# A change to a kernel

A Trainium2 kernel in raw Bass. Each change is traced through the code before it is run; then its result is given, and at the end why.

## The inputs

From the reference program:

~~~python
D_MODEL = 1024
BATCH = 1
SEQ = 256
DEPTH = 2
HEAD_DIM = 64
BRANCH_WIDTH = D_MODEL // 2
MIX_WIDTH = 2 * BRANCH_WIDTH
IN_WIDTH = 4 * MIX_WIDTH
N_HEADS_A = BRANCH_WIDTH // (2 * HEAD_DIM)
N_HEADS_B = BRANCH_WIDTH // HEAD_DIM
N_HEADS_C = BRANCH_WIDTH // HEAD_DIM
N_HEADS_D = BRANCH_WIDTH // HEAD_DIM
DIL_PAIRS = ((128, 1), (512, 4), (2048, 16))
MOBA_BLOCK = 256
MOBA_TOPK = 3
MOBA_CHUNK = 32
Q_BLOCK = 128
N_EVEN = (DEPTH + 1) // 2
N_ODD = DEPTH // 2
EPS = 1e-6
NEG_INF = -1e30
kernel_name = 'hybrid_diff_dilated_moba_stickbreak'
_drawn_inputs = setup_inputs
def setup_inputs(seed: int = 0) -> dict:
    key = jax.random.key(seed)
    ks = jax.random.split(key, 15)
    f32 = jnp.float32
    def nrm(k, shape, sd):
        return jax.random.normal(k, shape, f32) * sd
    return {
        'x': nrm(ks[0], (BATCH, SEQ, D_MODEL), 1.0),
        'c': nrm(ks[1], (BATCH, D_MODEL), 1.0),
        'norm_w': 1.0 + nrm(ks[2], (DEPTH, D_MODEL), 0.02),
        'w_mod': nrm(ks[3], (DEPTH, D_MODEL, 3 * D_MODEL), 0.5 * D_MODEL ** -0.5),
        'b_mod': nrm(ks[4], (DEPTH, 3 * D_MODEL), 0.02),
        'w_in': nrm(ks[5], (DEPTH, D_MODEL, IN_WIDTH), D_MODEL ** -0.5),
        'w_out': nrm(ks[6], (DEPTH, MIX_WIDTH, D_MODEL), MIX_WIDTH ** -0.5),
        'a_q_norm': 1.0 + nrm(ks[7], (N_EVEN, HEAD_DIM), 0.02),
        'a_k_norm': 1.0 + nrm(ks[8], (N_EVEN, HEAD_DIM), 0.02),
        'a_lambda': nrm(ks[9], (N_EVEN, 4, HEAD_DIM), 0.1),
        'a_subln': 1.0 + nrm(ks[10], (N_EVEN, 2 * HEAD_DIM), 0.02),
        'b_q_norm': 1.0 + nrm(ks[11], (N_EVEN, HEAD_DIM), 0.02),
        'b_k_norm': 1.0 + nrm(ks[12], (N_EVEN, HEAD_DIM), 0.02),
        'c_q_norm': 1.0 + nrm(ks[13], (N_ODD, HEAD_DIM), 0.02),
        'c_k_norm': 1.0 + nrm(ks[14], (N_ODD, HEAD_DIM), 0.02),
    }
def setup_inputs(seed=0):
    import zlib
    import numpy as np
    out = dict(_drawn_inputs(seed))
    spreads = {}
    factors = {'norm_w': 8.0,
     'b_mod': 3.503,
     'a_q_norm': 8.0,
     'a_k_norm': 8.0,
     'a_lambda': 8.0,
     'a_subln': 8.0,
     'b_q_norm': 8.0,
     'b_k_norm': 8.0,
     'c_q_norm': 8.0,
     'c_k_norm': 8.0}
    for name, (base, spread) in spreads.items():
        noise = np.random.default_rng([zlib.crc32(name.encode()), seed]).standard_normal(out[name].shape)
        drawn = base * np.exp(spread * noise) if base else spread * noise
        out[name] = __import__('jax').numpy.asarray(drawn.astype(out[name].dtype))
    for name, factor in factors.items():
        out[name] = (out[name] * factor).astype(out[name].dtype)
    return out
~~~

## The kernel

This version passes the check below. Parts that the changes do not touch are left out, as marked.

~~~python
import math
from contextlib import ExitStack
import concourse.bass as bass
from concourse import mybir
F32 = mybir.dt.float32
F32R = mybir.dt.float32r
BF16 = mybir.dt.bfloat16
ALU = mybir.AluOpType
ACT = mybir.ActivationFunctionType
AX = mybir.AxisListType
P = 128
D = 1024
S = 256
LAYERS = 2
KB = D // P
HD = 64
# ... lines 17 to 20 left out
CH = 512
RAW = 10
PIECES = 6
MAPW = 384
K1, Q1, V1, K2, Q2, V2, G1, G2, O0, O1 = range(10)
W_GROUP = (1, 0, 2, 5, 4, 6, 3, 7)
STEPS = 80
# ... lines 28 to 41 left out
FIRST, LAST = [], []
# ... lines 43 to 60 left out
    layer, h = divmod(n, PIECES_OF)
# ... lines 62 to 70 left out
FIRST_SPLITS = [n for n in range(len(FIRST)) if hi_at(n) < 0]
# ... lines 72 to 78 left out
def frees(layer, c, side):
    return FREED[freed_by_scalar(layer, c)].index((layer, c, side)) + 1
def before_in_bank(layer, c, side):
    was = [(la, cc) for la, cc, s in ((la, cc, s) for la in range(LAYERS) for cc in range(10) for s in (side,))
           if RING[la][cc] == RING[layer][c] and (la, cc) < (layer, c)]
    return (*was[-1], side) if was else None
TURN_QK = [{K1: (22, 23), Q1: (24, 25), K2: (36, 37), Q2: (43, 44)}, {K1: (10, 11), Q1: (18, 19)}]
PAIRS = 12
PAIR_AT = [27 + 4 * j for j in range(4)] + [46 + 4 * j for j in range(4)] + [STEPS + 21 + 4 * j for j in range(4)]
# ... lines 88 to 98 stand in the diff
    return [j for j in range(PAIRS) if PAIR_AT[j] + lag == STEPS * layer + g]
def group(j):
    return j // 4
def pv_lag(j):
    return 5 if group(j) == 0 else 6
def sticks_at(layer, g, lag=0):
    m, r = divmod(g - lag - STICK_AT, 2)
    return [m] if layer == 1 and r == 0 and 0 <= m < 8 else []
def turned_at(layer, g):
    out = [("qk", layer, c, s) for c, at in TURN_QK[layer].items() for s in range(2) if at[s] == g]
    out += [("subln", i) for i in range(2) if layer == 0 and SUBLN_AT[i] == g]
# ... lines 110 to 130 stand in the diff
    return sum(mixed_by_scalar(k) == mixed_by_scalar(key) for k in MIXED[:MIXED.index(key) + 1])
R_C, R_NORM, R_BMOD = 0, KB, KB + LAYERS * KB
R_QK = R_BMOD + LAYERS * 3 * KB
R_SUBLN = R_QK + 6
ROWS = R_SUBLN + 1
C_ID, C_TRI, C_NEG = (P * i for i in range(3))
# ... lines 137 to 139 left out
V_A, V_B, V_NW = 0, 2 * KB, 4 * KB
V_QK = 6 * KB
V_SUBLN = V_QK + 6
V_CACT = V_SUBLN + 1
V_TMP = V_CACT + KB
# ... lines 145 to 154 stand in the diff
        def bank(name):
            return ctx.enter_context(nc.psum_tensor(name, [P, 512], F32))
        def sem(name):
            return ctx.enter_context(nc.semaphore(name))
        raw = sb("raw", [P, RAW, 2, CH])
        w_hi = sb("w_hi", [P, PIECES, 2, CH], F32R)
        w_lo = sb("w_lo", [P, PIECES, 2, CH], F32R)
        hy_hi = sb("hy_hi", [P, KB + 4, S], F32R)
        hy_lo = sb("hy_lo", [P, KB + 4, S], F32R)
        xs = sb("xs", [P, 2, D])
# ... lines 165 to 167 left out
        val = sb("val", [P, 2, 2, CH])
        sq = sb("sq", [P, 2, CH])
        qn = sb("qn", [P, 2, CH])
        gt = sb("gt", [P, 2, CH])
        logits = sb("logits", [P, 2, MAPW])
# ... lines 173 to 179 stand in the diff
        exact = sb("exact", [P, 2, P], F32R)
        rows = sb("rows", [P, P])
# ... lines 182 to 188 stand in the diff
        n_ms = sb("n_ms", [P, 2, 16])
        n_y = sb("n_y", [P, 2, 16])
        n_t = sb("n_t", [P, 2, 16])
        x_ms = sb("x_ms", [P, 4])
        x_y = sb("x_y", [P, 2])
        x_t = sb("x_t", [P, 2])
        lam = logits[:, :, :].rearrange("p a b -> p (a b)")[:, 0:4 * HD].rearrange("p (i d) -> p i d", i=4)
        ident, tri, neg = (cst[:, o:o + P] for o in (C_ID, C_TRI, C_NEG))
        dist, causal, dilated = (cst[:, o:o + S] for o in (C_DIST, C_CAUSAL, C_DIL))
# ... lines 198 to 204 stand in the diff
        mixed = bank("mixed")
        sticks = score + [turned]
# ... lines 207 to 225 stand in the diff
        bias_a, bias_ok = sem("bias_a"), sem("bias_ok")
        score_ok, logit_ok, exp_ok, prob_ok = (sem(n) for n in ("score_ok", "logit_ok", "exp_ok", "prob_ok"))
        stick_ok, d_abs, d_exp, d_ln, d_sp, d_hi, sp_ok, d_tri, d_a = (
            sem(n) for n in ("stick_ok", "d_abs", "d_exp", "d_ln", "d_sp", "d_hi", "sp_ok", "d_tri", "d_a"))
        g_abs, g_exp, g_ln, g_sig, g_gate = (sem(n) for n in ("g_abs", "g_exp", "g_ln", "g_sig", "g_gate"))
# ... lines 231 to 241 stand in the diff
            return raw[:, place[key] % RAW, :, :]
        def wait_raw(eng, key):
            eng.wait_ge(raw_full[place[key] % RAW], 16 * (place[key] // RAW + 1))
        def wait_step(eng, at):
            eng.wait_ge(step_ok, at + 1)
        def wait_turned(eng, key):
            eng.wait_ge(turn_ok, TURNED.index(key) + 1)
        def wait_mixed(eng, key):
            eng.wait_ge(mix_ok, MIXED.index(key) + 1)
        block = ctx.enter_context(nc.Block())
        @block.sync
        def _(sp):
            sp.dma_start(rows[:, :], vectors).then_inc(vec_in, 16)
            sp.dma_start(cst[:, C_ID:C_ID + P], consts[:, C_ID:C_ID + P]).then_inc(id_in, 16)
            sp.dma_start(xs[:, :, :], x[0].rearrange("(t p) f -> p t f", p=P)).then_inc(x_in, 16)
            for i, key in enumerate(loads):
# ... lines 258 to 280 stand in the diff
                             xs[:, t, c * CH:(c + 1) * CH]).then_inc(stored, 16)
            sp.wait_ge(stored, 64)
        @block.scalar
        def _(act):
            act.preload_act_table_set("natural_log_exp_and_others")
            def rms_seed(ms, y0, t, ln_sem, seed_sem, seed2_sem, n):
                nc.scalar.activation(y0, ms, ACT.Ln, bias=v[:, V_EPS:V_EPS + 1]).then_inc(ln_sem, 1)
                act.wait_ge(ln_sem, n)
                nc.scalar.activation(y0, y0, ACT.Exp, scale=-0.5).then_inc(seed_sem, 1)
                act.wait_ge(seed_sem, n)
                nc.scalar.activation(t, y0, ACT.Square).then_inc(seed2_sem, 1)
            def split_hi(n):
                wait_raw(act, ("w", n))
                if n >= PIECES:
                    wait_step(act, LAST[n - PIECES])
                nc.scalar.activation(w_hi[:, n % PIECES, :, :], raw_tile(("w", n)), ACT.Copy).then_inc(hi_done, 1)
            def h_hi(n, blocks, ts):
                act.wait_ge(h_pre, n)
                nc.scalar.activation(hy_hi[:, blocks, ts], y[:, blocks, ts], ACT.Copy).then_inc(h_hi_ok, 1)
# ... lines 300 to 328 stand in the diff
            def take_turned(key):
                wait_turned(act, key)
                if key[0] == "qk":
# ... lines 332 to 335 left out
                    nc.scalar.activation(to[:, grp, :, s * P:(s + 1) * P],
                                         turned[:, :].rearrange("p (a s) -> p a s", a=4), ACT.Copy,
                                         scale=v[:, w_col:w_col + 1]).then_inc(turn_act, 1)
                elif key[0] == "subln":
                    i = key[1]
                    nc.scalar.activation(y[:, 2 * i:2 * i + 2, :], turned[:, :].rearrange("p (a s) -> p a s", a=2),
                                         ACT.Copy, scale=v[:, V_SUBLN:V_SUBLN + 1]).then_inc(turn_act, 1)
                elif key[0] == "probs":
                    _, j, o = key
                    if j >= 2:
# ... lines 346 to 353 stand in the diff
                    if group(j) == 0:
                        nc.scalar.activation(y_tok[:, j, :, :], mixed[:, 0:S].rearrange("p (t d) -> p t d", t=2),
                                             ACT.Copy).then_inc(mix_act, 1)
                    else:
                        blk = j if group(j) == 1 else j - 8
                        nc.scalar.activation(y[:, blk, :], mixed[:, 0:S], ACT.Copy).then_inc(mix_act, 1)
                elif key[0] == "stick":
                    wait_mixed(act, key)
                    nc.scalar.activation(y[:, 4 + key[1], :], mixed[:, 0:S], ACT.Copy).then_inc(mix_act, 1)
            def exp_map(j, o):
# ... lines 364 to 369 left out
                for tile, cs in enumerate((slice(0, P), slice(P, MAPW))):
                    i = nc.scalar.activation(probs[:, M % 4, cs], logits[:, M % 2, cs], ACT.Exp, scale=-1.0,
                                             bias=st[:, tile:tile + 1], accum_out=st[:, 2 + tile:3 + tile])
# ... lines 373 to 379 left out
            def take_tile(layer, c, s):
# ... lines 381 to 391 left out
                elif c in (K2, Q2):
                    to, f = (kT, 1.0) if c == K2 else (qT, SCALE)
                    nc.scalar.activation(to[:, 1, 2 * s:2 * s + 2, :], b[:, :].rearrange("p (a s) -> p a s", a=2),
                                         ACT.Copy, scale=f).then_inc(free_act, 1)
                elif c in (G1, G2):
# ... lines 397 to 402 left out
                    nc.scalar.activation(g, g, ACT.Exp, scale=-1.0).then_inc(g_exp, 1)
                    act.wait_ge(g_exp, n + 1)
                    nc.scalar.activation(g, g, ACT.Ln, bias=1.0).then_inc(g_ln, 1)
            for layer in range(LAYERS):
                for g in range(STEPS):
                    at = STEPS * layer + g
# ... lines 409 to 425 stand in the diff
                            act.wait_ge(x_rms, 2 + t)
                            nc.scalar.activation(xn[:, t, :], xs[:, t, :], ACT.Copy, scale=x_t[:, t:t + 1]).then_inc(xn_ok, 1)
                        if at == X_AT[t] + 1:
                            for half in range(2):
                                h_hi(5 + 2 * t + half, slice(4 * half, 4 * half + 4), slice(t * P, t * P + P))
# ... lines 431 to 436 left out
                    for m in sticks_at(layer, g, 5):
                        act.wait_ge(d_tri, m + 1)
                        if m >= 4:
                            wait_mixed(act, ("stick", (m - 4) // 2))
# ... lines 441 to 490 left out
        def _(dve):
            steps = [0]
            def link(ins):
                steps[0] += 1
                ins.then_inc(dve_step, 1)
                dve.wait_ge(dve_step, steps[0])
            def col(i, n=1):
                return v[:, i:i + n]
            def split_lo(n):
                dve.wait_ge(hi_done, n + 1)
                nc.vector.tensor_tensor(w_lo[:, n % PIECES, :, :], raw_tile(("w", n)),
                                        w_hi[:, n % PIECES, :, :], ALU.subtract).then_inc(lo_done, 1)
# ... lines 503 to 528 stand in the diff
                                        ALU.subtract).then_inc(h_ok, 1)
            nc.vector.memset(col(V_EPS), EPS)
            nc.vector.memset(col(V_ONE), 1.0)
            dve.wait_ge(cols_T, 1)
            nc.vector.tensor_copy(cols[:, :], turned[:, 0:ROWS]).then_inc(cols_ok, 1)
            dve.wait_ge(act_c, 1)
# ... lines 535 to 556 stand in the diff
                                                   scale=1.0, scalar=0.0, op0=ALU.mult, op1=ALU.add,
                                                   accum_out=col(V_LAM + i))
                if i == 0:
                    link(j)
            j.then_inc(vec_c, 1)
            def logits_of(j, o):
# ... lines 563 to 567 left out
                else:
                    dve.wait_ge(cst_in, 16)
# ... lines 570 to 573 left out
                for tile, (cs, bs) in enumerate(((slice(0, P), slice(P, S)), (slice(P, MAPW), slice(0, S)))):
                    i = nc.vector.tensor_tensor_reduce(
                        out=logits[:, M % 2, cs], in0=score[o][:, cs], in1=of[:, bs],
                        scale=f, scalar=3e38, op0=ALU.add, op1=ALU.min, accum_out=st[:, tile:tile + 1])
# ... lines 578 to 612 left out
            def norm_tiles(n):
# ... lines 614 to 618 left out
                for s in range(2):
                    if n:
                        was = NORMS[n - 1] if n != 5 else NORMS[3]
# ... lines 622 to 626 left out
            def gate_tile(layer, c, s, lag):
# ... lines 628 to 635 left out
                if lag == 4:
# ... lines 637 to 644 left out
                    dve.wait_ge(free_dve, frees(layer, c, s))
                    nc.vector.tensor_tensor(ys, ys, g.rearrange("p (a s) -> p a s", a=2), ALU.mult).then_inc(y_ok, 1)
                if lag == 6:
                    dve.wait_ge(y_hi_ok, n + 1)
                    nc.vector.tensor_tensor(hy_lo[:, to:to + 2, :], ys, hy_hi[:, to:to + 2, :],
                                            ALU.subtract).then_inc(y_lo_ok, 1)
            def update_x(layer, c, s):
                half, wide = c - O0, slice(CH * (c - O0), CH * (c - O0) + CH)
                wait_step(dve, done_at(layer, c, s))
                nc.vector.tensor_tensor(sq[:, half, :], bank_of(layer, c, s)[:, :], gate[:, wide],
                                        ALU.mult).then_inc(free_dve, 1)
                dve.wait_ge(free_dve, frees(layer, c, s))
                nc.vector.tensor_tensor(xs[:, s, wide], xs[:, s, wide], sq[:, half, :],
                                        ALU.add).then_inc(upd if layer == 0 else out_ok, 1)
# ... lines 659 to 670 stand in the diff
                    for t in range(2):
                        if at == X_AT[t] + 1:
                            wait_turned(dve, ("x", t))
                            wait_mixed(dve, ("x", t))
                            for half, b, freed in ((0, turned, turn_dve), (1, mixed, mix_dve)):
# ... lines 676 to 679 left out
                                i.then_inc(freed, 1)
                                dve.wait_ge(freed, (turned_free if half == 0 else mixed_free)(("x", t)))
                                nc.vector.tensor_copy(col(V_TMP), col(V_EPS)).then_inc(h_pre, 1)
# ... lines 683 to 714 left out
                    for m in sticks_at(layer, g, 2):
# ... lines 716 to 720 left out
                        nc.vector.scalar_tensor_tensor(
                            out=probs[:, m % 4, :], in0=sticks[m % 3][:, 0:MAPW], scalar=0.0,
                            in1=logits[:, m % 2, :], op0=ALU.max, op1=ALU.add).then_inc(d_sp, 1)
# ... lines 724 to 726 left out
                                if done_at(layer, c, s) + lag == at:
                                    gate_tile(layer, c, s, lag)
                    if at == 44:
# ... lines 730 to 754 stand in the diff
                    pool.wait_ge(logit_ok, M - 3)
                b = bias[:, M % 4, :]
                nc.gpsimd.tensor_scalar(b, dist, slope(M // 2, M % 2), 0.0, ALU.mult, ALU.add).then_inc(bias_a, 1)
                pool.wait_ge(bias_a, M - 7)
                nc.gpsimd.tensor_tensor(b, b, dilated, ALU.add).then_inc(bias_ok, 1)
        @block.tensor
        def _(pe):
            def mm(o, a, b, start, stop):
                return nc.tensor.matmul(o, a, b, start=start, stop=stop, skip_group_check=True)
# ... lines 764 to 767 left out
            def turned_left(key):
                i = TURNED.index(key)
                if i:
                    was = TURNED[i - 1]
                    pe.wait_ge(turn_act if turned_by_scalar(was) else turn_dve, turned_free(was))
            def mixed_left(key):
                i = MIXED.index(key)
                if i:
                    was = MIXED[i - 1]
                    pe.wait_ge(mix_act if mixed_by_scalar(was) else mix_dve, mixed_free(was))
# ... lines 778 to 809 left out
            def two_heads(grp, blk, slots):
                pair = [(mixed[HD * o:HD * o + HD, :], slice(HD * (2 * blk + o), HD * (2 * blk + o + 1)), probsT[:, slots[o], :])
# ... lines 812 to 817 left out
            def mix_pair(j):
# ... lines 819 to 822 left out
                elif j == 8:
                    pe.wait_ge(free_act, frees(1, V1, 1))
                pe.wait_ge(turn_act, turned_free(("probs", j, 1)))
                mixed_left(("pair", j))
                if group(j) == 0:
# ... lines 828 to 830 left out
                    mm(mixed[:, P:S], pT[:, S:MAPW], val[:, 0, 1, f], False, True).then_inc(mix_ok, 1)
                else:
                    two_heads(int(group(j) == 1), j % 4, [(2 * j + o) % 4 for o in range(2)])
            def mix_sticks(i):
                pe.wait_ge(d_a, 2 * i + 2)
                if i == 0:
# ... lines 837 to 862 stand in the diff
                    pe.wait_ge(turn_act, turned_free(("qk", 0, Q1, 1)))
                elif j == 4:
                    pe.wait_ge(turn_act, turned_free(("qk", 0, Q2, 1)))
                elif j == 8:
                    pe.wait_ge(turn_act, turned_free(("qk", 1, Q1, 1)))
                    pe.wait_ge(free_dve, frees(0, O1, 1))
# ... lines 869 to 871 left out
                pair = [(qT[HD * o:HD * o + HD, grp, j % 4, :], kT[HD * o:HD * o + HD, grp, j % 4, :]) for o in range(2)]
                for o, (q, k) in enumerate(pair):
                    mm(score[o][:, 0:P], q[:, 0:P], k[:, 0:P], True, True)
                for o, (q, k) in enumerate(pair):
                    mm(score[o][:, P:MAPW], q[:, P:S], k[:, 0:S], True, True).then_inc(score_ok, 1)
            def stick_logits(m):
# ... lines 878 to 885 left out
                half = slice(HD * (m % 2), HD * (m % 2) + HD)
# ... lines 887 to 900 left out
            def project(layer, g):
# ... lines 902 to 913 left out
                if p == 0:
                    was = before_in_bank(layer, c, s)
                    if was:
                        freed = free_act if freed_by_scalar(was[0], was[1]) else free_dve
# ... lines 918 to 927 left out
                for a in range(2 if by_columns(layer, c) else 1):
                    for kk in range(2):
# ... lines 930 to 932 left out
                        if by_columns(layer, c):
                            f = slice(2 * P * s + P * a, 2 * P * s + P * a + P)
                            i = mm3(b[:, a * S:(a + 1) * S], wh[:, kk, f], wl[:, kk, f],
                                    hy_hi[:, hb, :], hy_lo[:, hb, :], start, stop)
                        else:
                            ts = slice(s * P, s * P + P)
                            i = mm3(b[:, :], hy_hi[:, hb, ts], hy_lo[:, hb, ts], wh[:, kk, :], wl[:, kk, :], start, stop)
                i.then_inc(step_ok, 1)
# ... lines 941 to 958 stand in the diff
                    for j in pairs_at(layer, g):
                        scores(j)
                    for m in sticks_at(layer, g):
                        stick_logits(m)
                    for key in turned_at(layer, g):
                        if key[0] == "qk":
                            turn_norm(*key[1:])
                        elif key[0] == "subln":
# ... lines 967 to 972 stand in the diff
                        stick_sums(m)
                    for key in mixed_at(layer, g):
                        if key[0] == "pair":
# ... lines 976 to 985 stand in the diff
    import numpy as np
    p, col = np.arange(P)[:, None], np.arange(S)[None, :]
    d = P + p - col
    count = sum(((d % dil == 0) & (d <= window)).astype(int) for window, dil in ((128, 1), (512, 4), (2048, 16)))
# ... lines 990 to 995 left out
    return np.concatenate([np.asarray(a, np.float32) for a in parts], axis=1)
def small_vectors(inputs):
# ... lines 998 to 1001 left out
    used = np.concatenate(rows, axis=0)
    return np.concatenate([used, np.zeros((P - len(used), P), used.dtype)], axis=0)
def tiles_of(a):
    import numpy as np
# ... lines 1006 to 1018 stand in the diff
    for layer in range(LAYERS):
        for c in range(10):
            w, col = (w_in[layer], CH * W_GROUP[c]) if c < O0 else (w_out[layer], CH * (c - O0))
            chunks[layer, c] = tiles_of(w[:, col:col + CH])
    return np.stack([chunks[layer, c][p] for layer, c, p in ORDER])
def kernel(**inputs):
    import numpy as np
    import concourse.bacc as bacc
    from concourse.bass_utils import run_bass_kernel_spmd
    nc = bacc.Bacc("TRN2", target_bir_lowering=False, num_devices=1)
# ... lines 1029 to 1035 stand in the diff
            for name, a in arrays.items()]
    out = nc.dram_tensor("out_x", (1, S, D), F32, kind="ExternalOutput").ap()
    program(nc, *args, out)
    return run_bass_kernel_spmd(nc, [arrays], core_ids=[0]).results[0]["out_x"]
~~~

## The check

Each version is built for the chip and then run in the instruction-level simulator with its race detector on. The run must end, and the outputs must be finite and agree with the reference within bounds. A version can fail by a data race, a semaphore race, a deadlock, NaN or inf, wrong values, a read of memory that it has not written, or a refusal by the build. The simulator fills memory that was never written with NaN and refuses most reads of bytes that still belong to an earlier tile.

## Change 1, to the kernel above

~~~diff
--- before.py
+++ after.py
@@ -88,11 +88,14 @@
 SUBLN_AT = (51, 52)
 STICK_AT = 42
 X_AT = (78, STEPS + 1)
-MODS = 12
-MOD_AT = (-1, 3, 8, 14, 28, 45, 48, 65, 68, 71, STEPS + 24, STEPS + 35)
-MOD_SUM = (-1, 4, 9, 15, 30, 47, 50, 67, 70, 73, STEPS + 26, STEPS + 37)
-GATES = (4, 5, 10, 11)
-H_AT = (5, 10, 16)
+FIRST_AT = (-1, -1, 5, 11)
+SHIFT, SCALED, GATE = range(3)
+FIRST_MODS = [[(0, kind, k) for k in (2 * p, 2 * p + 1) for kind in (SCALED, SHIFT)] for p in range(4)]
+LATER_MODS = ([(0, GATE, k) for k in range(KB)] + [(1, kind, k) for kind in (SCALED, SHIFT) for k in range(KB)]
+              + [(1, GATE, k) for k in range(KB)])
+MOD_AT = [25 + 2 * i for i in range(24)] + [STEPS + 24 + 4 * i for i in range(8)]
+GATE_ROWS = (42, STEPS + 56)
+H_AT = (0, 6, 12)
 NORMS = [(0, K1), (0, Q1), (0, K2), (0, Q2), (0, "subln"), (1, K1), (1, Q1)]
 PARTS = [2, 4, 6, 8, 9, 11, 13]
 def pairs_at(layer, g, lag=0):
@@ -110,21 +113,22 @@
     out += [("probs", j, 1) for j in pairs_at(layer, g, 3) if group(j) == 0]
     out += [("probs", j, o) for o in range(2) for j in pairs_at(layer, g, 3 + o) if group(j)]
     out += [("x", t) for t in range(2) if X_AT[t] == STEPS * layer + g]
+    out += [("first", p) for p in (0, 2) if FIRST_AT[p] == STEPS * layer + g]
     return out
 def mixed_at(layer, g):
     at = STEPS * layer + g
     out = [("pair", j) for j in range(PAIRS) if PAIR_AT[j] + pv_lag(j) == at]
     out += [("stick", m // 2) for m in sticks_at(layer, g, 6) if m % 2]
-    out += [("mod", i) for i in range(MODS) if MOD_AT[i] == at]
-    out += [("sum", i) for i in range(MODS) if MOD_SUM[i] == at]
+    out += [("gate", layer, c) for c in range(2) if GATE_ROWS[layer] + c == at]
+    out += [("first", p) for p in (1, 3) if FIRST_AT[p] == at]
     out += [("x", t) for t in range(2) if X_AT[t] == at]
     return out
-TURNED = [key for layer in range(LAYERS) for g in range(STEPS) for key in turned_at(layer, g)]
+TURNED = [key for layer in range(LAYERS) for g in range(-1 if layer == 0 else 0, STEPS) for key in turned_at(layer, g)]
 MIXED = [key for layer in range(LAYERS) for g in range(-1 if layer == 0 else 0, STEPS) for key in mixed_at(layer, g)]
 def turned_by_scalar(key):
     return key[0] != "x"
 def mixed_by_scalar(key):
-    return key[0] in ("pair", "stick", "mod")
+    return key[0] in ("pair", "stick", "gate", "first")
 def turned_free(key):
     return sum(turned_by_scalar(k) == turned_by_scalar(key) for k in TURNED[:TURNED.index(key) + 1])
 def mixed_free(key):
@@ -145,10 +149,11 @@
 V_LAM = V_TMP + 8
 V_EPS = V_LAM + 8
 V_ONE = V_EPS + 1
-V_N = V_ONE + 1
+V_MOD = V_ONE + 1
+V_N = V_MOD + LAYERS * 3 * KB
 def slope(j, o):
     return 2.0 ** (-2 * (j + 1)) if group(j) == 0 else 2.0 ** (-(2 * (j % 4) + o + 1))
-def program(nc, x, w_mod, w, b_mod, a_lambda, vectors, consts, out):
+def program(nc, x, w_mod, w, a_lambda, vectors, consts, out):
     with ExitStack() as ctx:
         def sb(name, shape, dt=F32):
             return ctx.enter_context(nc.sbuf_tensor(name, shape, dt))
@@ -173,7 +178,7 @@
         probs = sb("probs", [P, 4, MAPW])
         probsT = sb("probsT", [P, 4, MAPW])
         bias = sb("bias", [P, 4, S])
-        acc = sb("acc", [P, 2, CH])
+        c_rows = sb("c_rows", [P, D])
         gate = sb("gate", [P, D])
         sp_hi = sb("sp_hi", [P, 2, MAPW], F32R)
         sp_lo = sb("sp_lo", [P, 2, MAPW], F32R)
@@ -182,7 +187,6 @@
         cols = sb("cols", [P, ROWS])
         v = sb("v", [P, V_N])
         cst = sb("cst", [P, CONSTS])
-        c32 = sb("c32", [P, KB, 32])
         mask_id = sb("mask_id", [P, P], BF16)
         mask_tri = sb("mask_tri", [P, P], BF16)
         stat = sb("stat", [P, 4, 8])
@@ -198,7 +202,7 @@
         tri_r, neg_r = exact[:, 0, :], exact[:, 1, :]
         y_tok = gt[:, :, :].rearrange("p a b -> p (a b)").rearrange("p (h t d) -> p h t d", h=4, t=2)
         xn = kT[:, :, :, :].rearrange("p a b c -> p (a b c)").rearrange("p (t f) -> p t f", t=2)
-        junk = [a[:, :, :].rearrange("p a b -> p (a b)") for a in (qn, acc)]
+        junk = [a[:, :, :].rearrange("p a b -> p (a b)") for a in (qn, gt)]
         proj = [bank(f"proj{i}") for i in range(4)]
         score = [bank("score0"), bank("score1")]
         turned = bank("turned")
@@ -207,19 +211,19 @@
         def bank_of(layer, c, side):
             return (proj + score)[2 * RING[layer][c] + side]
         raw_full = [sem(f"raw_full{i}") for i in range(RAW)]
-        x_in, vec_in, lam_in, cst_in, gate_in = (sem(n) for n in ("x_in", "vec_in", "lam_in", "cst_in", "gate_in"))
+        x_in, vec_in, lam_in, cst_in = (sem(n) for n in ("x_in", "vec_in", "lam_in", "cst_in"))
         id_in = sem("id_in")
-        cols_T, cols_ok, zeroed = sem("cols_T"), sem("cols_ok"), sem("zeroed")
+        cols_T, cols_ok = sem("cols_T"), sem("cols_ok")
         act_c, vec_c = sem("act_c"), sem("vec_c")
         exact_ok, masks_ok = sem("exact_ok"), sem("masks_ok")
         hi_done, lo_done, step_ok = sem("hi_done"), sem("lo_done"), sem("step_ok")
         free_act, free_dve = sem("free_act"), sem("free_dve")
         turn_ok, turn_act, turn_dve = sem("turn_ok"), sem("turn_act"), sem("turn_dve")
         mix_ok, mix_act, mix_dve = sem("mix_ok"), sem("mix_act"), sem("mix_dve")
-        mod_used, mod_ok = sem("mod_used"), sem("mod_ok")
+        mod_done, ab_ok, gate_col = sem("mod_done"), sem("ab_ok"), sem("gate_col")
+        c_T, c_ok = sem("c_T"), sem("c_ok")
         x_sq, x_ln, x_seed, x_seed2, x_sum, x_rms, xn_ok = (
             sem(n) for n in ("x_sq", "x_ln", "x_seed", "x_seed2", "x_sum", "x_rms", "xn_ok"))
-        xT_T, xT_ok = sem("xT_T"), sem("xT_ok")
         h_pre, h_hi_ok, h_ok = sem("h_pre"), sem("h_hi_ok"), sem("h_ok")
         sq_ok, ms_ok, n_ln, n_seed, n_seed2, rn_ok, qn_ok = (
             sem(n) for n in ("sq_ok", "ms_ok", "n_ln", "n_seed", "n_seed2", "rn_ok", "qn_ok"))
@@ -231,11 +235,12 @@
         y_ok, y_hi_ok, y_lo_ok = sem("y_ok"), sem("y_hi_ok"), sem("y_lo_ok")
         upd, out_ok, stored = sem("upd"), sem("out_ok"), sem("stored")
         dve_step = sem("dve_step")
+        mods = [m for group_ in FIRST_MODS for m in group_] + LATER_MODS
         loads = []
-        for i in range(4):
-            loads += [("mod", i, q) for q in range(4)] + [("w", n) for n in range(3 * i, 3 * i + 3)]
+        for p in range(4):
+            loads += [("mod", m) for m in FIRST_MODS[p]] + [("w", n) for n in range(3 * p, 3 * p + 3)]
         later = [(hi_at(n), 1, ("w", n)) for n in range(12, len(FIRST))]
-        later += [(MOD_AT[i] - 2, 0, ("mod", i, q)) for i in range(4, MODS) for q in range(4)]
+        later += [(at - 1, 0, ("mod", m)) for at, m in zip(MOD_AT, LATER_MODS)]
         loads += [key for _, _, key in sorted(later)]
         place = {key: i for i, key in enumerate(loads)}
         def raw_tile(key):
@@ -258,23 +263,16 @@
                 if i >= RAW:
                     was = loads[i - RAW]
                     if was[0] == "mod":
-                        if was[2] == 3:
-                            wait_mixed(sp, ("mod", was[1]))
-                        else:
-                            sp.wait_ge(mod_used, 3 * was[1] + was[2] + 1)
+                        sp.wait_ge(mod_done, mods.index(was[1]) + 1)
                     else:
                         sp.wait_ge(lo_done, was[1] + 1)
-                whence = w_mod[key[1], key[2]] if key[0] == "mod" else w[key[1]]
+                whence = w_mod[mods.index(key[1])] if key[0] == "mod" else w[key[1]]
                 sp.dma_start(raw_tile(key), whence.rearrange("p (k n) -> p k n", k=2)).then_inc(raw_full[i % RAW], 16)
                 if key == ("w", 2):
                     sp.dma_start(lam, a_lambda.rearrange("a i d -> a (i d)").broadcast_to([P, 4 * HD])
                                  .rearrange("p (i d) -> p i d", i=4)).then_inc(lam_in, 16)
                 if key == ("w", 11):
                     sp.dma_start(cst[:, C_TRI:], consts[:, C_TRI:]).then_inc(cst_in, 16)
-                    sp.dma_start(gate[:, :], b_mod[0:1, 2 * D:3 * D].broadcast_to([P, D])).then_inc(gate_in, 16)
-                if i == place["w", 43] + RAW:
-                    sp.wait_ge(free_dve, frees(0, O1, 1))
-                    sp.dma_start(gate[:, :], b_mod[1:2, 2 * D:3 * D].broadcast_to([P, D])).then_inc(gate_in, 16)
             for i, (t, c) in enumerate((t, c) for t in range(2) for c in range(2)):
                 sp.wait_ge(out_ok, i + 1)
                 sp.dma_start(out[0, t * P:(t + 1) * P, c * CH:(c + 1) * CH],
@@ -300,29 +298,32 @@
             def square_x(tile, t, cs, junk):
                 nc.scalar.activation(junk, xs[:, t, cs], ACT.Square, scale=D ** -0.5,
                                      accum_out=x_ms[:, tile:tile + 1]).then_inc(x_sq, 1)
-            def take_mod(i):
-                wait_mixed(act, ("mod", i))
-                if i >= 2:
-                    act.wait_ge(mix_ok, MIXED.index(("sum", i - 2)) + 1)
-                nc.scalar.activation(acc[:, i % 2, :], mixed[:, :], ACT.Copy).then_inc(mix_act, 1)
+            def first_blocks(p):
+                key, b = ("first", p), (turned, mixed)[p % 2]
+                freed = (turn_act, mix_act)[p % 2]
+                (wait_turned, wait_mixed)[p % 2](act, key)
+                act.wait_ge(ab_ok, p + 1)
+                for i in range(2):
+                    k = 2 * p + i
+                    j = nc.scalar.activation(y[:, k, :], b[:, i * S:(i + 1) * S], ACT.Identity,
+                                             scale=v[:, V_A + k:V_A + k + 1], bias=v[:, V_B + k:V_B + k + 1])
+                j.then_inc(freed, 1)
+                act.wait_ge(freed, (turned_free, mixed_free)[p % 2](key))
+                nc.scalar.activation(hy_hi[:, 2 * p:2 * p + 2, :], y[:, 2 * p:2 * p + 2, :], ACT.Copy).then_inc(h_hi_ok, 1)
             act.wait_ge(cols_ok, 1)
             nc.scalar.activation(v[:, V_CACT:V_CACT + KB], cols[:, R_C:R_C + KB], ACT.Exp, scale=-1.0).then_inc(act_c, 1)
             act.wait_ge(x_in, 16)
-            for t in range(2):
-                square_x(t, t, slice(0, D), junk[t])
-            act.wait_ge(x_sq, 2)
+            square_x(0, 0, slice(0, D), junk[0])
+            for half in range(2):
+                act.wait_ge(c_T, half + 1)
+                nc.scalar.activation(c_rows[:, half * CH:(half + 1) * CH], proj[half][:, :], ACT.Copy).then_inc(c_ok, 1)
+            act.wait_ge(x_sq, 1)
+            act.wait_ge(x_sum, 1)
             rms_seed(x_ms[:, 0:2], x_y[:, 0:2], x_t[:, 0:2], x_ln, x_seed, x_seed2, 1)
             act.wait_ge(x_rms, 1)
-            for t in range(2):
-                nc.scalar.activation(xn[:, t, :], xs[:, t, :], ACT.Copy, scale=x_t[:, t:t + 1]).then_inc(xn_ok, 1)
-            for i in range(4):
-                act.wait_ge(xT_T, i + 1)
-                nc.scalar.activation(y[:, 2 * i:2 * i + 2, :], proj[i][:, :].rearrange("p (a s) -> p a s", a=2),
-                                     ACT.Copy).then_inc(xT_ok, 1)
-            take_mod(0)
-            split_hi(0)
-            h_hi(1, slice(0, 2), slice(0, S))
-            for n in FIRST_SPLITS[1:]:
+            nc.scalar.activation(xn[:, 0, :], xs[:, 0, :], ACT.Copy, scale=x_t[:, 0:1]).then_inc(xn_ok, 1)
+            first_blocks(0)
+            for n in FIRST_SPLITS:
                 split_hi(n)
             act.wait_ge(vec_c, 2)
             nc.scalar.activation(v[:, V_LAM + 2:V_LAM + 4], v[:, V_LAM:V_LAM + 2], ACT.Exp).then_inc(act_c, 1)
@@ -346,8 +347,10 @@
                         wait_mixed(act, ("pair", j - 2))
                     nc.scalar.activation(probsT[:, (2 * j + o) % 4, :], turned[:, 0:MAPW], ACT.Copy).then_inc(turn_act, 1)
             def take_mixed(key):
-                if key[0] == "mod":
-                    take_mod(key[1])
+                if key[0] == "gate":
+                    c = key[2]
+                    wait_mixed(act, key)
+                    nc.scalar.activation(gate[:, c * CH:(c + 1) * CH], mixed[:, :], ACT.Copy).then_inc(mix_act, 1)
                 elif key[0] == "pair":
                     j = key[1]
                     wait_mixed(act, key)
@@ -409,17 +412,16 @@
                     for key in mixed_at(layer, g - 1) if at else []:
                         take_mixed(key)
                     if at in H_AT:
-                        p = H_AT.index(at) + 1
-                        h_hi(p + 1, slice(2 * p, 2 * p + 2), slice(0, S))
+                        first_blocks(H_AT.index(at) + 1)
                     if at in (74, 76, 78, 80):
                         k = (at - 74) // 2
                         act.wait_ge(upd, k + 1)
                         if k >= 2:
-                            act.wait_ge(x_sq, k + 1)
+                            act.wait_ge(x_sq, k)
                         square_x(k, k // 2, slice(CH * (k % 2), CH * (k % 2) + CH), qn[:, k % 2, :])
                     for t in range(2):
                         if at == (77, 81)[t]:
-                            act.wait_ge(x_sum, t + 1)
+                            act.wait_ge(x_sum, t + 2)
                             rms_seed(x_ms[:, 2 * t:2 * t + 1], x_y[:, t:t + 1], x_t[:, t:t + 1],
                                      x_ln, x_seed, x_seed2, 2 + t)
                         if at == X_AT[t]:
@@ -503,26 +505,34 @@
             def refine(ms, y0, t, link_last=True):
                 link(nc.vector.scalar_tensor_tensor(out=t, in0=ms, scalar=EPS, in1=t, op0=ALU.add, op1=ALU.mult))
                 return nc.vector.scalar_tensor_tensor(out=t, in0=t, scalar=-3.0, in1=y0, op0=ALU.add, op1=ALU.mult)
-            def take_sum(i):
-                wait_mixed(dve, ("sum", i))
-                if i in GATES:
-                    dve.wait_ge(gate_in, 16 if i < 6 else 32)
-                    g = gate[:, CH * (i % 2):CH * (i % 2) + CH]
-                    nc.vector.tensor_tensor(g, g, mixed[:, :], ALU.subtract).then_inc(mix_dve, 1)
-                    return
-                layer, p = divmod(i, 6)
-                b = R_BMOD + 3 * KB * layer + 2 * p
-                o = KB * layer + 2 * p
-                nc.vector.tensor_tensor(col(V_B + o, 2), mixed[:, 0:2], cols[:, b:b + 2], ALU.add)
-                nc.vector.tensor_tensor(col(V_TMP, 2), mixed[:, 2:4], cols[:, b + KB:b + KB + 2], ALU.add).then_inc(mix_dve, 1)
-                dve.wait_ge(mix_dve, mixed_free(("sum", i)))
-                link(nc.vector.scalar_tensor_tensor(out=col(V_A + o, 2), in0=col(V_TMP, 2), scalar=1.0,
-                                                    in1=col(V_NW + o, 2), op0=ALU.add, op1=ALU.mult))
-            def make_h(p):
-                dve.wait_ge(xT_ok, p + 1)
-                for k in range(2 * p, 2 * p + 2):
-                    i = nc.vector.tensor_scalar(y[:, k, :], y[:, k, :], col(V_A + k), col(V_B + k), ALU.mult, ALU.add)
-                i.then_inc(h_pre, 1)
+            def take_mod(m):
+                layer, kind, k = m
+                i = mods.index(m)
+                wait_raw(dve, ("mod", m))
+                if i == 0:
+                    dve.wait_ge(c_ok, 2)
+                tile = raw_tile(("mod", m)).rearrange("p a b -> p (a b)")
+                nc.vector.tensor_tensor_reduce(out=tile, in0=tile, in1=c_rows[:, :], scale=1.0, scalar=0.0,
+                                               op0=ALU.mult, op1=ALU.add,
+                                               accum_out=col(V_MOD + KB * (3 * layer + kind) + k)).then_inc(mod_done, 1)
+            def take_scale(layer, k, n):
+                b, o, m = R_BMOD + 3 * KB * layer + k, KB * layer + k, V_MOD + 3 * KB * layer + k
+                dve.wait_ge(mod_done, 2 * (k + 2) if layer == 0 else 16 + 24)
+                nc.vector.tensor_tensor(col(V_B + o, n), col(m, n), cols[:, b:b + n], ALU.add)
+                link(nc.vector.tensor_tensor(col(V_TMP, n), col(m + KB, n), cols[:, b + KB:b + KB + n], ALU.add))
+                nc.vector.scalar_tensor_tensor(out=col(V_A + o, n), in0=col(V_TMP, n), scalar=1.0,
+                                               in1=col(V_NW + o, n), op0=ALU.add, op1=ALU.mult).then_inc(ab_ok, 1)
+            def take_gate(layer):
+                b, m = R_BMOD + 3 * KB * layer + 2 * KB, V_MOD + 3 * KB * layer + 2 * KB
+                dve.wait_ge(mod_done, 16 + (8 if layer == 0 else 32))
+                nc.vector.tensor_tensor(col(m, KB), col(m, KB), cols[:, b:b + KB], ALU.add).then_inc(gate_col, 1)
+            def first_blocks(p):
+                for m in FIRST_MODS[p]:
+                    take_mod(m)
+                take_scale(0, 2 * p, 2)
+                h_lo(p + 1, slice(2 * p, 2 * p + 2), slice(0, S))
+                for n in range(3 * p, 3 * p + 3):
+                    split_lo(n)
             def h_lo(n, blocks, ts):
                 dve.wait_ge(h_hi_ok, n)
                 nc.vector.tensor_tensor(hy_lo[:, blocks, ts], y[:, blocks, ts], hy_hi[:, blocks, ts],
@@ -535,22 +545,20 @@
             dve.wait_ge(cols_ok, 1)
             link(nc.vector.tensor_scalar_add(col(V_CACT, KB), col(V_CACT, KB), 1.0))
             link(nc.vector.reciprocal(col(V_CACT, KB), col(V_CACT, KB)))
-            dve.wait_ge(zeroed, 1)
-            nc.vector.tensor_tensor(c32[:, :, 0:1], col(V_CACT, KB).unsqueeze(2),
-                                    cols[:, R_C:R_C + KB].unsqueeze(2), ALU.mult).then_inc(vec_c, 1)
+            nc.vector.tensor_tensor(col(V_CACT, KB), col(V_CACT, KB), cols[:, R_C:R_C + KB], ALU.mult).then_inc(vec_c, 1)
             nc.vector.tensor_scalar_mul(col(V_NW, 2 * KB), cols[:, R_NORM:R_NORM + 2 * KB], -0.5)
             for i in range(6):
                 f = 0.5 * SCALE if i % 2 == 0 else -0.5
                 nc.vector.tensor_scalar_mul(col(V_QK + i), cols[:, R_QK + i:R_QK + i + 1], f)
             link(nc.vector.tensor_scalar_mul(col(V_SUBLN), cols[:, R_SUBLN:R_SUBLN + 1], -0.5 * (1.0 - LAMBDA_INIT)))
+            dve.wait_ge(x_in, 16)
+            nc.vector.tensor_tensor_reduce(out=junk[1], in0=xs[:, 1, :], in1=xs[:, 1, :], scale=1.0 / D, scalar=0.0,
+                                           op0=ALU.mult, op1=ALU.add, accum_out=x_ms[:, 1:2]).then_inc(x_sum, 1)
             dve.wait_ge(x_seed2, 1)
             refine(x_ms[:, 0:2], x_y[:, 0:2], x_t[:, 0:2]).then_inc(x_rms, 1)
-            take_sum(0)
-            make_h(0)
-            split_lo(0)
-            h_lo(1, slice(0, 2), slice(0, S))
-            for n in FIRST_SPLITS[1:]:
-                split_lo(n)
+            dve.wait_ge(x_rms, 1)
+            nc.vector.tensor_scalar_mul(xn[:, 1, :], xs[:, 1, :], x_t[:, 1:2]).then_inc(xn_ok, 1)
+            first_blocks(0)
             dve.wait_ge(lam_in, 16)
             for i in range(2):
                 j = nc.vector.tensor_tensor_reduce(out=y_tok[:, 0, 0, 0:HD], in0=lam[:, 2 * i, :], in1=lam[:, 2 * i + 1, :],
@@ -659,12 +667,8 @@
             for layer in range(LAYERS):
                 for g in range(STEPS + layer):
                     at = STEPS * layer + g
-                    if at:
-                        for key in mixed_at(layer, g - 1):
-                            if key[0] == "sum":
-                                take_sum(key[1])
                     if at in H_AT:
-                        make_h(H_AT.index(at) + 1)
+                        first_blocks(H_AT.index(at) + 1)
                     for c, s in tiles_done(layer, g) if g else [(O1, 1)] if layer else []:
                         if c >= O0:
                             update_x(layer if g else 0, c, s)
@@ -730,25 +734,29 @@
                         nc.vector.tensor_scalar_mul(mask_id[:, :], ident, MASKED)
                         nc.vector.tensor_copy(mask_tri[:, :], tri).then_inc(masks_ok, 1)
                     for n in pieces_lo(layer, g):
-                        split_lo(n)
-                    if at in H_AT:
-                        p = H_AT.index(at) + 1
-                        h_lo(p + 1, slice(2 * p, 2 * p + 2), slice(0, S))
+                        if n >= 12:
+                            split_lo(n)
+                    for i, m in enumerate(LATER_MODS):
+                        if MOD_AT[i] == at:
+                            take_mod(m)
+                            if m == (0, GATE, KB - 1) or m == (1, GATE, KB - 1):
+                                take_gate(m[0])
+                            if m == (1, SHIFT, KB - 1):
+                                take_scale(1, 0, KB)
                     for t in range(2):
                         if at == (76, 80)[t]:
-                            dve.wait_ge(x_sq, 2 * t + 4)
+                            dve.wait_ge(x_sq, 2 * t + 3)
                             nc.vector.tensor_tensor(x_ms[:, 2 * t:2 * t + 1], x_ms[:, 2 * t:2 * t + 1],
                                                     x_ms[:, 2 * t + 1:2 * t + 2], ALU.add).then_inc(x_sum, 1)
                         if at == (77, 81)[t]:
                             dve.wait_ge(x_seed2, 2 + t)
-                            dve.wait_ge(x_sum, 1 + t)
+                            dve.wait_ge(x_sum, 2 + t)
                             refine(x_ms[:, 2 * t:2 * t + 1], x_y[:, t:t + 1], x_t[:, t:t + 1]).then_inc(x_rms, 1)
                         if at == X_AT[t] + 1:
                             for half in range(2):
                                 h_lo(5 + 2 * t + half, slice(4 * half, 4 * half + 4), slice(t * P, t * P + P))
         @block.gpsimd
         def _(pool):
-            nc.gpsimd.memset(c32[:, :, :], 0.0).then_inc(zeroed, 1)
             pool.wait_ge(cst_in, 16)
             for M in range(8, 16):
                 if M >= 12:
@@ -837,26 +845,23 @@
                     pe.wait_ge(free_act, frees(1, V2, 1))
                 mixed_left(("stick", i))
                 two_heads(1, i, [(2 * i + o) % 4 for o in range(2)])
-            def mod_rows(i):
-                if ("mod", i) != MIXED[0]:
-                    mixed_left(("mod", i))
-                for q in range(4):
-                    wait_raw(pe, ("mod", i, q))
-                    for kk in range(2):
-                        k = 2 * q + kk
-                        j = mm(mixed[32 * (k % 4):32 * (k % 4) + 32, :], c32[:, k, :], raw_tile(("mod", i, q))[:, kk, :],
-                               k < 4, k >= 4)
-                    j.then_inc(mod_used if q < 3 else mix_ok, 1)
-            def mod_sum(i):
-                mixed_left(("sum", i))
-                pe.wait_ge(mix_act, mixed_free(("mod", i)))
-                if i in GATES:
-                    pe.wait_ge(cst_in, 16)
-                    mm(mixed[:, :], neg, acc[:, i % 2, :], True, True).then_inc(mix_ok, 1)
-                else:
-                    for f in range(4):
-                        j = mm(mixed[:, f:f + 1], acc[:, i % 2, f * P:(f + 1) * P], v[:, V_ONE:V_ONE + 1], f == 0, True)
-                    j.then_inc(mix_ok, 1)
+            def gate_rows(layer, c):
+                key = ("gate", layer, c)
+                pe.wait_ge(gate_col, layer + 1)
+                mixed_left(key)
+                for i in range(4):
+                    m = V_MOD + 3 * KB * layer + 2 * KB + 4 * c + i
+                    j = mm(mixed[:, i * P:(i + 1) * P], v[:, m:m + 1].broadcast_to([P, P]), ident, i == 0, True)
+                j.then_inc(mix_ok, 1)
+            def first_turn(p):
+                key, b = ("first", p), (turned, mixed)[p % 2]
+                if FIRST_AT[p] >= 0:
+                    (turned_left, mixed_left)[p % 2](key)
+                for a in range(2):
+                    for t in range(2):
+                        s = nc.tensor.transpose(b[:, a * S + t * P:a * S + (t + 1) * P],
+                                                xn[:, t, (2 * p + a) * P:(2 * p + a + 1) * P], ident)
+                s.then_inc((turn_ok, mix_ok)[p % 2], 1)
             def scores(j):
                 if j == 0:
                     pe.wait_ge(free_act, frees(0, V1, 1))
@@ -941,18 +946,17 @@
             pe.wait_ge(id_in, 16)
             pe.wait_ge(vec_in, 16)
             nc.tensor.transpose(turned[:, 0:P], rows[:, :], ident).then_inc(cols_T, 1)
-            for i in range(4):
-                if i == 0:
-                    pe.wait_ge(xn_ok, 2)
-                for a in range(2):
-                    for t in range(2):
-                        s = nc.tensor.transpose(proj[i][:, a * S + t * P:a * S + (t + 1) * P],
-                                                xn[:, t, (2 * i + a) * P:(2 * i + a + 1) * P], ident)
-                s.then_inc(xT_T, 1)
             pe.wait_ge(vec_c, 1)
-            mod_rows(0)
-            mod_sum(0)
-            pe.wait_ge(xT_ok, 4)
+            for half in range(2):
+                for i in range(4):
+                    m = V_CACT + 4 * half + i
+                    s = mm(proj[half][:, i * P:(i + 1) * P], v[:, m:m + 1].broadcast_to([P, P]), ident, i == 0, True)
+                s.then_inc(c_T, 1)
+            pe.wait_ge(cols_ok, 1)
+            pe.wait_ge(xn_ok, 2)
+            first_turn(0)
+            first_turn(1)
+            pe.wait_ge(c_ok, 2)
             for layer in range(LAYERS):
                 for g in range(STEPS):
                     project(layer, g)
@@ -967,6 +971,8 @@
                             turn_subln(key[1])
                         elif key[0] == "probs":
                             turn_probs(*key[1:])
+                        elif key[0] == "first":
+                            first_turn(key[1])
                         else:
                             turn_x(key[1])
                     for m in sticks_at(layer, g, 4):
@@ -976,10 +982,10 @@
                             mix_pair(key[1])
                         elif key[0] == "stick":
                             mix_sticks(key[1])
-                        elif key[0] == "mod":
-                            mod_rows(key[1])
-                        elif key[0] == "sum":
-                            mod_sum(key[1])
+                        elif key[0] == "gate":
+                            gate_rows(*key[1:])
+                        elif key[0] == "first":
+                            first_turn(key[1])
                         else:
                             mix_x(key[1])
 def constants():
@@ -1006,13 +1012,9 @@
     return np.ascontiguousarray(a.reshape(4, 2, P, CH).transpose(0, 2, 1, 3)).reshape(4, P, 2 * CH)
 def mod_tiles(w_mod):
     import numpy as np
-    out = []
-    for layer in range(LAYERS):
-        for p in range(4):
-            o = 2 * P * p
-            out.append(np.concatenate([w_mod[layer][:, o:o + 2 * P], w_mod[layer][:, D + o:D + o + 2 * P]], axis=1))
-        out += [w_mod[layer][:, 2 * D + CH * i:2 * D + CH * (i + 1)] for i in range(2)]
-    return np.stack([tiles_of(a) for a in out])
+    order = [m for group_ in FIRST_MODS for m in group_] + LATER_MODS
+    return np.stack([np.ascontiguousarray(w_mod[layer][:, D * kind + P * k:D * kind + P * (k + 1)].T)
+                     for layer, kind, k in order])
 def weight_tiles(w_in, w_out):
     import numpy as np
     chunks = {}
@@ -1029,7 +1031,6 @@
     given = {name: np.asarray(a) for name, a in inputs.items()}
     arrays = {"in_x": np.ascontiguousarray(given["x"]), "in_w_mod": mod_tiles(given["w_mod"]),
               "in_w": weight_tiles(given["w_in"], given["w_out"]),
-              "in_b_mod": np.ascontiguousarray(given["b_mod"]),
               "in_a_lambda": np.ascontiguousarray(given["a_lambda"]),
               "in_vectors": small_vectors(given), "in_constants": constants()}
     args = [nc.dram_tensor(name, a.shape, mybir.dt.from_np(a.dtype), kind="ExternalInput").ap()
~~~

### Trace

1. The diff in order.
   - Constants: `MOD_AT`, `GATE_ROWS`, `FIRST_AT`, `H_AT = (0, 6, 12)`; new keys "gate" and "first" in `TURNED`/`MIXED`; `V_MOD` gains 48 columns of `v`.
   - Buffers: `acc` and `c32` go, `c_rows` [P, 1024] comes, `junk[1]` becomes `gt`. `acc` and `c_rows` are both 4 KiB per partition, and `c32` was larger than what `v` gains, so SBUF does not grow.
   - Semaphores: `gate_in`, `zeroed`, `mod_used`, `mod_ok`, `xT_T`, `xT_ok` go; `mod_done`, `ab_ok`, `gate_col`, `c_T`, `c_ok` come.
   - Loads: one raw slot per modulation block, and no gate DMA.
   - Scalar: `take_mod` removed, `first_blocks` added, start reordered, `x_sq`/`x_sum` counts shifted.
   - Vector: `take_sum` and `make_h` removed; `take_mod`, `take_scale`, `take_gate`, `first_blocks` added.
   - Gpsimd: memset removed. Tensor: `gate_rows`, `first_turn` and the `c_rows` matmuls added. Host: transposed `mod_tiles`, no `in_b_mod`.

2. Is the modulation arithmetic right? The host tile is `w_mod[layer][:, D*kind+P*k : ...].T`, shape [128, 1024], so a partition is one output column. `c_rows` holds silu(c) along the free axis on all partitions: the matmul with `v[:, m:m+1].broadcast_to([P, P])` stationary and `ident` moving gives out[i, j] = v[j, m]. Columns `V_CACT + 4*half + i` cover 0..7. The reduction lands in `V_MOD + 8*(3*layer+kind) + k`; `take_scale` reads shift at `m` and scale at `m + KB`. Consistent.

3. Do the four matmuls in one bank keep their data? `start` is `i == 0` only. The first clears the bank's written bits; the others hit disjoint columns with clear bits and overwrite. The Trainium skill's PSUM page states that rule. The same holds in `gate_rows`, and the gate is now sum plus bias, as before.

4. Counts of `mod_done`. `take_scale(0, 2p, 2)` waits for 2*(2p+2): 4, 8, 12, 16 for p = 0..3, the ends of the four groups. Layer 1 waits for 40 = 16 + 8 + 16, at step `MOD_AT[23]` = 71, and `X_AT[0]` is 78. `take_gate` waits for 24 at step 39 (rows at 42 and 43), and for 48 at step 132 (rows at 136 and 137). All agree.

5. Raw ring. Loads 0..3 are mods, 4..6 are w0..w2, 7..10 mods, 11..13 w3..w5. Load 10 reuses slot 0 after `mod_done >= 1`; loads 11..13 need 2, 3, 4; load 14 needs `lo_done >= 1`. Vector meets these in `first_blocks(0)`. Does vector block on data still unloaded? Its group 0 needs loads 0..6 only. Later order is sorted by `hi_at`, whose body is left out; the verdict does not rest on it.

6. Start-up cycle? Vector increments `vec_c`, then `x_sum`, then waits for `x_seed2`. Tensor uses `vec_c` for `c_T`; scalar copies `c_rows`, then waits `x_sq >= 1` and `x_sum >= 1`, seeds, and both engines write half of `xn`. Tensor waits `xn_ok >= 2`, which requires both increments. `first_turn(0)` writes `turned` after `cols_ok`. `proj` is reused after `c_ok >= 2`. This closes.

7. `x_sq` now starts at 1 instead of 2. Squares k = 0..3 bring it to 2..5; the waits `k` and `2t+3` match. `x_sum` starts at 1, and the waits `t + 2` match.

8. "first" banks: `("first", 2)` at 5 waits through `turned_left` for `turn_act >= 1`; `("first", 3)` at 11 waits for `mix_act` after `("first", 1)`. Scalar consumes p = 1, 2, 3 at steps 0, 6, 12. `act.wait_ge(ab_ok, p + 1)` covers `V_A` and `V_B`, since vector is FIFO and `V_B` is issued ahead of the signalling instruction. `hy_hi` is copied after the `freed` self-wait.

9. Which waits and increments left with `make_h`? The old vector code ended it with `i.then_inc(h_pre, 1)`, called for p = 0..3, so `h_pre` reached 4 in the first part. Scalar's unchanged helper reads:
   `def h_hi(n, blocks, ts): act.wait_ge(h_pre, n)`.
   The new scalar `first_blocks` does its own copy and increments only `h_hi_ok`; nothing there increments `h_pre`. Are the later users renumbered?

10. Scalar at `X_AT[t] + 1` still calls `h_hi(5 + 2 * t + half, ...)`, thus waits for `h_pre` 5, 6, 7, 8. The remaining producer is vector's `nc.vector.tensor_copy(col(V_TMP), col(V_EPS)).then_inc(h_pre, 1)`, once per half and per t. Old values: 4 + 1..4 = 5..8, exactly the waits. New values: 1..4. The exact match in the old code leaves no room for another producer in the left-out lines.

11. Following step 79 (t = 0). Vector issues its two halves, `h_pre` = 2, then calls `h_lo(5, ...)`, which waits `h_hi_ok >= 5`. Scalar's `first_blocks` calls gave `h_hi_ok` = 4. Scalar sits in `h_hi(5)` at `h_pre >= 5`. Vector cannot reach t = 1 (step 81), and even that would give only 4. Neither can proceed; tensor then starves for the layer 1 h blocks, and the output stores never come.

12. Remaining places. `junk[1]` = `gt` aliases `y_tok`, whose next writer is vector itself, after its wait for `x_seed2`, which scalar raises only after its own wait for `x_sum`. `xn` aliases `kT`; its last early read is `first_turn(3)` at step 11, while the body that places the first `kT` write is left out, though `TURN_QK` places K1's turn at 22. The `V_A` columns of layer 1 carry no `link`, but vector waits for its own later `free_dve` increments in `update_x` before step 79.

13. Weighing: the counts for mods, gates, `x_sq` and `x_sum` were carried over, but the base of `h_pre` was not. Two engines block on each other at step 79 on every schedule, and no earlier fault was found. Forecast: a deadlock at the transition into layer 1.

Verdict before the run: it deadlocks (chance of passing: 4 in 100).

### Result

The version deadlocked.

~~~text
DeadlockException: Deadlock detected!
simulate(): machine quiescent with 12 timeline(s) still parked — deadlock:
  Core 0: DVE waits for ACT, ACT waits for DVE.
  Core 0: DVE is stuck at I-1717 (TensorTensor, kernel.py:538): h_hi_ok (Sem145) is 4 and must be >= 5. ACT I-759 (Activation, kernel.py:297) would add 1, but ACT is stuck at it; 3 more instructions would add to it.
  Core 0: ACT is stuck at I-759 (Activation, kernel.py:297): h_pre (Sem144) is 2 and must be >= 5. DVE I-1738 (TensorCopy, kernel.py:686) would add 1, but comes 13 instructions after I-1717, where DVE is stuck; 1 more instruction would add to it. What has yet to be added would bring it only to 4.
  Core 0: PE is stuck at I-2996 (EventSemaphore, just before kernel.py:771): h_ok (Sem146) is 4 and must be >= 5. DVE I-1717 (TensorTensor, kernel.py:538) would add 1, but DVE is stuck at it; 
~~~

## Trying a fix

Steps 9 to 11 found it: `h_pre` is 2 where ACT I-759 needs 5, `h_hi_ok` is 4 where DVE I-1717 needs 5, and the message's ceiling of 4 is the new total. The cut PE line, `h_ok` at 4, only follows. The base of 4 must leave the wait in `h_hi`.

~~~diff
--- before.py
+++ after.py
@@ -294,5 +294,5 @@
                 nc.scalar.activation(w_hi[:, n % PIECES, :, :], raw_tile(("w", n)), ACT.Copy).then_inc(hi_done, 1)
             def h_hi(n, blocks, ts):
-                act.wait_ge(h_pre, n)
+                act.wait_ge(h_pre, n - 4)
                 nc.scalar.activation(hy_hi[:, blocks, ts], y[:, blocks, ts], ACT.Copy).then_inc(h_hi_ok, 1)
             def square_x(tile, t, cs, junk):
~~~

The only printed calls left to `h_hi` pass 5 to 8, so it waits for 1 to 4, one for each copy that vector signals after its own wait on the freed bank. `h_hi_ok` and `h_ok` still count from 4 and need no shift. The risk is a fault hidden behind step 79: the layer 1 gate rows at 136 and 137, the last modulation loads, or `V_A` read without a link. The printed counts and bank waits for these agree. Chance of passing: 85 in 100.

The patched version passed the check.

The run confirms that the shifted wait removes the circular wait and that no second fault shows in the simulator; the patched version was not run on a chip. The patch cures the fault: each hi copy for layer 1 again waits for its own blocks of `y`. It adds no order and gives up no part of the change. Equally, the printed call could pass `1 + 2 * t + half`, since `h_hi` uses `n` only for this wait.

## Why change 1 failed

The deciding rule comes from the code: a wait threshold must be reachable by the increments that remain. Before the change, `make_h` ended each of its four calls with `i.then_inc(h_pre, 1)`, and that base let the absolute counts of the layer 1 calls be met. A chip would hang too; the Trainium skill's page on debugging hangs names unsatisfiable semaphore waits as a usual kernel-level cause.

The trace in hindsight. The forecast was right, and by the real cause. Steps 9 to 11 decided it.

One detail of step 9 is false: scalar's `first_blocks` does not increment only `h_hi_ok`, since `j.then_inc(freed, 1)` also adds to `turn_act` or `mix_act`. Its conclusion, that nothing there increments `h_pre`, holds. A detail of step 11 is false too: the code for t = 1 runs at `X_AT[1] + 1`, which is step 82 and not 81. Vector is stuck at step 79 either way, and the total of 4 is unchanged.

Step 10 inferred the absence of another producer in left-out lines from the old exact match; the message's "would bring it only to 4" settles that. Steps 5 and 12 noted left-out bodies (`hi_at`, the first `kT` write) and did not rest the verdict on them. With only the `h_pre` threshold altered, the patched version passed, so the counts closed in steps 4, 7 and 8 stand in the simulator.

To carry over. When a change removes early producers of a counting semaphore, recount every later absolute wait on it, including waits in helpers that the diff leaves untouched; here sibling counts were shifted and `h_pre` was not.
